# A change to a kernel

A Trainium2 kernel in raw Bass. Each change is traced through the code before it is run; then its result is given, and at the end why.

## The inputs

From the reference program:

~~~python
D_MODEL = 1024
BATCH = 1
SEQ = 512
DEPTH = 2
GRID_W = 64
CTX_LEN = 256
EPS = 1e-6
ROPE_THETA = 10000.0
Q_BLOCK = 128
A_HEADS = 8
A_NOPE = 64
A_ROPE = 32
A_V = 64
A_QK = A_NOPE + A_ROPE
KV_LORA = 256
Q_LORA = 768
A_WIDTH = A_HEADS * A_V
B_HEADS = 4
B_DK = 64
B_DV = 128
B_KW = B_HEADS * B_DK
B_WIDTH = B_HEADS * B_DV
GATE_RANK = 16
GATE_TAU = 16.0
CHUNK = 64
C_HEADS = 16
C_HD = 64
C_WIDTH = C_HEADS * C_HD
WIN_ROWS = 8
WIN_COLS = 16
EVEN_SPLITS = (Q_LORA, KV_LORA, A_ROPE, A_WIDTH, B_KW, B_KW, B_WIDTH, 2 * GATE_RANK, B_WIDTH)
EVEN_IN = sum(EVEN_SPLITS)
ODD_IN = 4 * C_WIDTH
N_EVEN = (DEPTH + 1) // 2
N_ODD = DEPTH // 2
DEPTH_2 = 4
N_MIXERS = 3
D_INNER = D_MODEL
PLE_DIM = 256
CONV_WIDTH = 3
SSM_GROUP = 16
SSM_STATE = 64
SSM_GROUPS = D_INNER // SSM_GROUP
DT_MIN = 1e-3
DT_MAX = 1e-1
RWKV_HEAD = 64
RWKV_HEADS = D_INNER // RWKV_HEAD
DECAY_LORA = 64
ICLR_LORA = 64
RWKV_GN_EPS = 64e-5
LN_EPS = 1e-5
DN_ALPHA = (2 * DEPTH_2) ** 0.25
N_RWKV = DEPTH_2 // 3
def setup_inputs(seed=0):
    out = dict(first_inputs(seed))
    for name, value in second_inputs(seed + 1).items():
        if name != "x":
            out[name + "_2"] = value
    return out
def setup_inputs(seed=0):
    import zlib
    import numpy as np
    out = dict(_drawn_inputs(seed))
    spreads = {}
    factors = {'norm_g': 4.378,
     'ada_b': 4.06,
     'ev_q_norm': 8.0,
     'ev_w_uq': 5.714,
     'ev_kv_norm': 8.0,
     'ev_q_gain': 8.0,
     'ev_k_gain': 8.0,
     'ev_gate_b': 8.0,
     'ev_gla_norm': 8.0,
     'od_q_gain': 8.0,
     'od_k_gain': 8.0,
     'od_rpb': 8.0,
     'ssm_lam_re_2': 64.0,
     'ssm_lam_im_2': 64.0,
     'ssm_log_dt_2': 64.0,
     'ssm_b_re_2': 64.0,
     'ssm_b_im_2': 64.0,
     'ssm_c_re_2': 64.0,
     'ssm_c_im_2': 64.0,
     'ssm_w_glu_2': 3.755,
     'ssm_b_glu_2': 200.0,
     'rwkv_w1_2': 8.0,
     'rwkv_w2_2': 8.0,
     'rwkv_a0_2': 8.0,
     'rwkv_a1_2': 8.0,
     'rwkv_a2_2': 8.0,
     'rwkv_k_k_2': 8.0,
     'rwkv_k_a_2': 8.0,
     'rwkv_lnx_g_2': 8.0,
     'rwkv_lnx_b_2': 64.0,
     'ln_b_2': 2.851}
    for name, (base, spread) in spreads.items():
        noise = np.random.default_rng([zlib.crc32(name.encode()), seed]).standard_normal(out[name].shape)
        drawn = base * np.exp(spread * noise) if base else spread * noise
        out[name] = jnp.asarray(drawn.astype(out[name].dtype))
    for name, factor in factors.items():
        out[name] = (out[name] * factor).astype(out[name].dtype)
    return out
~~~

## The kernel

This version passes the check below. Parts that the changes do not touch are left out, as marked.

~~~python
from contextlib import ExitStack
import concourse.bass as bass
from concourse import mybir
F32 = mybir.dt.float32
FR = mybir.dt.float32r
ALU = mybir.AluOpType
ACT = mybir.ActivationFunctionType
AX = mybir.AxisListType.X
P = 128
D = 1024
KT = D // P
SEQ, CTX = 512, 256
TOK = SEQ + CTX
# ... lines 14 to 32 left out
        self.sem, self.base = sem, 0
    def rise(self, n):
        self.base += n
    def next(self):
        self.base += 1
        return self.base
class Core:
    def __init__(self, nc, ctx):
# ... lines 41 to 45 left out
        self.dve_step, self.act_step, self.pool_step = (Count(self.sem(n)) for n in ("vector_step", "scalar_step", "gpsimd_step"))
# ... lines 47 to 80 left out
def products(K, name, units, beside=None, before=None, load=None):
    nc = K.nc
    base = K.first.get(name, 0)
# ... lines 84 to 94 left out
    with nc.Block() as block:
# ... lines 96 to 114 left out
        def _(dve):
# ... lines 116 to 121 left out
            if beside:
                beside(dve)
# ... lines 124 to 130 left out
        def _(sp):
            if load:
                sp.dma_start(*load).then_inc(loaded.sem, 16)
# ... lines 134 to 136 left out
            if load:
                sp.wait_ge(loaded.sem, loaded.base + 16)
    if load:
# ... lines 140 to 143 left out
def dense(K, name, src, groups, n_out, finish, kt=KT, m=P, beside=None, load=None, on_pool=None):
    nc = K.nc
    base = K.first[name]
# ... lines 147 to 150 left out
    through = [sum(len(x) for x in of[:e]) for e in range(n_out)]
# ... lines 152 to 160 left out
    with ExitStack() as ctx:
# ... lines 162 to 166 left out
        with nc.Block() as block:
# ... lines 168 to 185 left out
            def _(dve):
                def weights(e):
# ... lines 188 to 190 left out
                    dve.tensor_tensor(wl[:, e % 2, :, :], columns_of(e), wh[:, e % 2, :, :].bitcast(F32), ALU.subtract).then_inc(w_low.sem, 1)
                weights(0)
                for n, (k, g) in enumerate(inputs):
                    dve.wait_ge(x_high.sem, x_high.base + n + 1)
                    dve.tensor_tensor(xl[:, k, span(g)], src(k, g), xh[:, k, span(g)].bitcast(F32), ALU.subtract).then_inc(x_low.sem, 1)
                late = beside
# ... lines 197 to 227 left out
            def _(sp):
                if load:
                    sp.dma_start(*load).then_inc(loaded.sem, 16)
# ... lines 231 to 233 left out
                if load:
                    sp.wait_ge(loaded.sem, loaded.base + 16)
    if load:
# ... lines 237 to 244 left out
def norms(K, items, ones, scale, eps, apply, kind="rms", buffers=None):
# ... lines 246 to 251 left out
    with ExitStack() as ctx:
# ... lines 253 to 257 left out
        with nc.Block() as block:
            @block.scalar
            def _(act):
                def take_root(i):
# ... lines 262 to 267 left out
                    else:
                        nc.scalar.activation(root[0:rows, i % 2, 0:n], K.psum[0:rows, i % 2, 0:n], ACT.Sqrt,
                                             bias=eps[0:rows, :], scale=scale).then_inc(root_done.sem, 1)
# ... lines 271 to 312 left out
def head_norms(K, B, items, rows, per, scale, eps, apply, kind="rms", before=None):
# ... lines 314 to 317 left out
    order = [[it for it in items if it[1] == g] for g in groups]
    last = [sum(len(o) for o in order[:n + 1]) for n in range(len(order))]
    every = [it for o in order for it in o]
    select = "pick2" if per == 2 else "pick1"
    with ExitStack() as ctx:
# ... lines 323 to 328 left out
        with nc.Block() as block:
            @block.scalar
            def _(act):
# ... lines 332 to 335 left out
                for n, g in enumerate(groups):
# ... lines 337 to 339 left out
                    else:
                        nc.scalar.activation(root[:, n, 0:g[1]], K.psum[0:32, n, 0:g[1]], ACT.Sqrt, bias=eps[0:32, :],
                                             scale=scale).then_inc(root_done.sem, 1)
            @block.tensor
            def _(pe):
                i = 0
                for n, o in enumerate(order):
# ... lines 347 to 352 left out
                for n, o in enumerate(order):
# ... lines 354 to 364 left out
            def _(dve):
# ... lines 366 to 369 left out
                for n, g in enumerate(groups):
# ... lines 371 to 380 left out
                    dve.tensor_tensor(split[32:64, n, 0:g[1]], x, high.bitcast(F32), ALU.subtract).then_inc(root_used.sem, 1)
# ... lines 382 to 398 left out
def shape_constants():
# ... lines 400 to 417 left out
    out = [("ident", np.eye(P)), ("ones", np.ones((P, P))), ("ones64", same(i, 64)),
# ... lines 419 to 424 left out
           ("eps", np.stack([np.full(P, EPS), np.full(P, LN_EPS), np.full(P, GN_EPS), np.full(P, 1.5707963), np.full(P, 1.0)], 1))]
# ... lines 426 to 472 left out
def one_engine(K, engine, program):
    with K.nc.Block() as block:
        {"vector": block.vector, "scalar": block.scalar, "gpsimd": block.gpsimd}[engine](program)
# ... lines 476 to 479 left out
def act_to(nc, dst, func):
    def f(eng, _, ps):
        return nc.scalar.activation(dst, ps, func)
    return f
# ... lines 484 to 494 left out
def modulation(K, B, layer):
    nc = K.nc
    name = f"modulation{layer}"
    base, n_tiles, half = K.first[name], 6, KT // 2
    pieces = [(t, h) for t in range(n_tiles) for h in range(2)]
    high, low, used, row_done, summed = (K.count(n) for n in (
        "weights_high", "weights_low", "product_done", "scalar_part", "sum_done"))
    prepared = K.count("setup_ready")
    with ExitStack() as ctx:
# ... lines 504 to 507 left out
        with nc.Block() as block:
# ... lines 509 to 522 left out
            def _(dve):
# ... lines 524 to 526 left out
                dve.tensor_tensor(cond[:, :, 2:4], B.scond[:, :, :], cond[:, :, 0:2].bitcast(F32), ALU.subtract).then_inc(prepared.sem, 1)
                for i, (t, h) in enumerate(pieces):
# ... lines 529 to 531 left out
                    dve.tensor_tensor(wl[:, i % 2, :, :], K.slot(base + t)[:, h * half:(h + 1) * half, :], wh[:, i % 2, :, :].bitcast(F32),
                                      ALU.subtract).then_inc(low.sem, 1)
                dve.wait_ge(summed.sem, summed.base + 1)
                bias = B.col("ada_b")[:, 24 * layer:24 * layer + 24].unsqueeze(2).to_broadcast([P, 24, 2])
                dve.tensor_tensor(B.mod[:, layer, :, :], K.psum[:, 7, 0:48].rearrange("p (c z) -> p c z", z=2), bias, ALU.add)
            @block.tensor
            def _(pe):
                pe.wait_ge(prepared.sem, prepared.base + 3)
                for i, (t, h) in enumerate(pieces):
                    pe.wait_ge(low.sem, low.base + i + 1)
# ... lines 542 to 553 left out
            def _(sp):
                for t in range(n_tiles):
                    sp.wait_ge(low.sem, low.base + 2 * (t + 1))
                    K.send_weights(sp, base + t + RING)
    for c in (high, low, used):
# ... lines 559 to 562 left out
class Buffers:
    pass
def setup(K, B, A):
    nc = K.nc
    loaded, x_in = K.count("setup_loaded"), K.count("activations_loaded")
    with nc.Block() as block:
        @block.sync
        def _(sp):
            sp.dma_start(B.cols[:, :], A["columns"]).then_inc(loaded.sem, 16)
            sp.dma_start(B.consts[:, :], A["constants"]).then_inc(loaded.sem, 16)
            sp.dma_start(B.X[:, :, :], A["x"].rearrange("(k p) t -> p k t", p=P)).then_inc(x_in.sem, 16)
            sp.dma_start(B.XC[:, :, :], A["ctx"].rearrange("(k p) t -> p k t", p=P)).then_inc(x_in.sem, 16)
            for n in range(RING):
                K.send_weights(sp, n)
            sp.wait_ge(loaded.sem, loaded.base + 32)
            sp.wait_ge(x_in.sem, x_in.base + 32)
        @block.scalar
        def _(act):
            act.wait_ge(loaded.sem, loaded.base + 32)
            nc.scalar.activation(B.scond.rearrange("p k c -> p (k c)"), B.col("cond"), ACT.Silu)
    loaded.rise(32)
    x_in.rise(32)
def normed(K, B, H):
    def apply(dve, r, g):
        for k in range(KT):
            i = dve.tensor_tensor(H[:, k, span(g)], B.x(k, g), r, ALU.mult)
        return i
    norms(K, [([B.x(k, g) for k in range(KT)], g) for g in (LAT, CTXG)], B.const("ones"), 1.0 / D, B.eps(0), apply)
def modulated(K, B, layer, H):
    nc = K.nc
    gains = K.count("vector_part")
    with nc.Block() as block:
        @block.vector
        def _(dve):
            for c in (1, 0):
                dve.scalar_tensor_tensor(B.gain[:, :, c], B.mod[:, layer, 8:16, c], 1.0, B.col("norm_g")[:, 8 * layer:8 * layer + 8],
                                         ALU.add, ALU.mult).then_inc(gains.sem, 1)
            dve.wait_ge(gains.sem, gains.base + 2)
            for k in range(KT):
                x = H[:, k, span(LAT)]
                dve.tensor_scalar(x, x, B.gain[:, k, 0:1], B.mod[:, layer, k, 0:1], ALU.mult, ALU.add)
        @block.scalar
        def _(act):
            act.wait_ge(gains.sem, gains.base + 1)
            for k in range(KT):
                x = H[:, k, span(CTXG)]
                nc.scalar.activation(x, x, ACT.Identity, scale=B.gain[:, k, 1:2], bias=B.mod[:, layer, k, 1:2])
    gains.rise(2)
def gla(K, B, ctx, H, A):
    nc = K.nc
    zb = K.sb(ctx, "gla_out", [P, B_HEADS, TOK])
    with ExitStack() as tmp:
        big = K.sb(tmp, "gla_state", [P, 8 * TOK])
        gq = big[:, 0:2 * TOK].rearrange("p (j t) -> p j t", j=2)
        gk = big[:, 2 * TOK:4 * TOK].rearrange("p (j t) -> p j t", j=2)
        bs = big[:, 4 * TOK:6 * TOK].rearrange("p (j t) -> p j t", j=2)
        ex = big[:, 6 * TOK:8 * TOK].rearrange("p (j t) -> p j t", j=2)
        st = big[:, :].rearrange("p (z j c e) -> p z j c e", z=2, j=2, c=NCH)
        lr = big[0:32, 4 * TOK:5 * TOK]
        gw = big[0:32, 5 * TOK:5 * TOK + 512].rearrange("p (z c) -> p z c", z=2)
        def take(e, g):
            if e < 4:
                return "vector", copy_to((gq if e < 2 else gk)[:, e % 2, span(g)])
            return "scalar", act_to(nc, zb[:, e - 4, span(g)], ACT.Silu)
        dense(K, "gla_qkz", lambda k, g: H[:, k, span(g)], (LAT, CTXG), 8, take)
        gv = K.sb(tmp, "gla_v", [P, TOK // P, 512])
        units = []
        for t in range(TOK // P):
            units.append((0, 0, P, 512, lambda w, t=t: [(H[:, k, t * P:(t + 1) * P], w[:, k, :]) for k in range(KT)],
                          "vector", copy_to(gv[:, t, :])))
        for g in (LAT, CTXG):
            units.append((1, 0, 32, g[1], lambda w, g=g: [(w[:, k, :], H[:, k, span(g)]) for k in range(KT)], "scalar", act_to(nc, lr[:, span(g)], ACT.Copy)))
        products(K, "gla_v", units)
        go = K.sb(tmp, "gla_kd", [P, 4, TOK])
# ... lines 637 to 642 stand in the diff
            @block.gpsimd
            def _(pool):
                nc.gpsimd.memset(gw[:, :, :], 0.0).then_inc(cleared.sem, 1)
            @block.sync
            def _(sp):
                sp.wait_ge(cleared.sem, cleared.base + 1)
                for z in range(2):
                    sp.dma_start(gw[16 * z:16 * z + 16, z, :], A["ev_gate_w"][0, z]).then_inc(loaded.sem, 16)
            @block.tensor
            def _(pe):
                pe.wait_ge(loaded.sem, loaded.base + 32)
                for i in range(4):
                    z, j = i // 2, i % 2
                    for n, g in enumerate((LAT, CTXG)):
                        nc.tensor.matmul(K.psum[:, 2 * i + n, 0:g[1]], gw[:, z, j * P:(j + 1) * P], lr[:, span(g)], start=True,
                                         stop=True).then_inc(logits.sem, 1)
            @block.scalar
            def _(act):
                for i in range(4):
                    act.wait_ge(logits.sem, logits.base + 2 * i + 2)
# ... lines 663 to 682 stand in the diff
        a1.rise(8)
        v1.rise(4)
        with nc.Block() as block:
            @block.vector
            def _(dve):
                for i in range(4):
                    z, j = i // 2, i % 2
                    g, b = gl[:, i, :], bs[:, i % 2, :]
                    qt, kt, kd = (x[:, j, :] for x in dirs[z])
                    if i >= 2:
                        dve.wait_ge(a1.sem, a1.base + 3 * i - 3)
                    dve.tensor_scalar(g, g, 1.0 / TAU, None, ALU.mult).then_inc(K.dve_step.sem, 1)
                    dve.wait_ge(K.dve_step.sem, K.dve_step.next())
                    dve.tensor_tensor_scan(b, B.const("restart"), g, 0.0, ALU.mult, ALU.add).then_inc(K.dve_step.sem, 1)
                    dve.wait_ge(K.dve_step.sem, K.dve_step.next())
                    bc = b.rearrange("p (c t) -> p c t", t=CH)
                    gc = g.rearrange("p (c t) -> p c t", t=CH)
                    dve.tensor_copy(decay[:, z, j, :], bc[:, :, CH - 1]).then_inc(K.dve_step.sem, 1)
                    dve.wait_ge(K.dve_step.sem, K.dve_step.next())
                    total = decay[:, z, j, :].unsqueeze(2).to_broadcast([P, NCH, CH])
                    if z == 1:
                        dve.tensor_tensor(bc, total, bc, ALU.subtract).then_inc(K.dve_step.sem, 1)
                        dve.wait_ge(K.dve_step.sem, K.dve_step.next())
                        dve.tensor_tensor(b, b, g, ALU.add).then_inc(K.dve_step.sem, 1)
                        dve.wait_ge(K.dve_step.sem, K.dve_step.next())
                    dve.tensor_tensor(gc, total, bc, ALU.subtract).then_inc(v1.sem, 1)
                    dve.wait_ge(a1.sem, a1.base + 3 * i + 3)
                    dve.scalar_tensor_tensor(qt, gq[:, j, :], float(B_DK) ** -0.5, qt, ALU.mult, ALU.mult)
                    dve.tensor_tensor(kt, gk[:, j, :], kt, ALU.mult)
                    dve.tensor_tensor(kd, gk[:, j, :], kd, ALU.mult)
            @block.scalar
            def _(act):
                for i in range(4):
                    z, j = i // 2, i % 2
                    qt, kt, kd = (x[:, j, :] for x in dirs[z])
                    act.wait_ge(v1.sem, v1.base + i + 1)
                    nc.scalar.activation(qt, bs[:, i % 2, :], ACT.Exp).then_inc(a1.sem, 1)
                    nc.scalar.activation(kt, bs[:, i % 2, :], ACT.Exp, scale=-1.0).then_inc(a1.sem, 1)
                    nc.scalar.activation(kd, gl[:, i, :], ACT.Exp).then_inc(a1.sem, 1)
                nc.scalar.activation(decay.rearrange("p z j c -> p (z j c)"), decay.rearrange("p z j c -> p (z j c)"), ACT.Exp)
        a1.rise(12)
        v1.rise(4)
        kdT = gl.rearrange("p a t -> p (a t)").rearrange("p (z t c) -> p z t c", z=2, c=256)
        units = []
        for z in range(2):
            for j in range(2):
                for t in range(TOK // P):
                    units.append((None, 0, P, P, lambda w, z=z, j=j, t=t: ("T", dirs[z][2][:, j, t * P:(t + 1) * P], B.const("ident")),
                                  ("vector", "scalar")[t % 2], (copy_to if t % 2 == 0 else lambda d: act_to(nc, d, ACT.Copy))(kdT[:, z, t, j * P:(j + 1) * P])))
        products(K, "", units)
        order = [[8, 9, 10, 11] + list(range(8)), [11, 10, 9, 8] + list(range(7, -1, -1))]
        sum_done, state_done = K.count("product_done"), K.count("vector_freed")
        work = [(n, z, j) for n in range(NCH - 1) for z in range(2) for j in range(2)]
        with nc.Block() as block:
            @block.tensor
            def _(pe):
                for i, (n, z, j) in enumerate(work):
                    if i >= 8:
                        pe.wait_ge(state_done.sem, state_done.base + i - 7)
                    c = order[z][n]
                    r = slice(CH * (c % 2), CH * (c % 2) + CH)
                    for h in range(2):
                        mm = nc.tensor.matmul(K.psum[CH * h:CH * h + CH, i % 8, 0:B_DV], kdT[r, z, c // 2, j * P + CH * h:j * P + CH * h + CH],
                                              gv[r, c // 2, (2 * j + h) * B_DV:(2 * j + h + 1) * B_DV], start=True, stop=True)
                    mm.then_inc(sum_done.sem, 1)
            @block.vector
            def _(dve):
                for z in range(2):
                    i = dve.memset(st[:, z, :, order[z][0], :], 0.0)
                i.then_inc(K.dve_step.sem, 1)
                dve.wait_ge(K.dve_step.sem, K.dve_step.next())
                for i, (n, z, j) in enumerate(work):
                    c, nxt = order[z][n], order[z][n + 1]
                    dve.wait_ge(sum_done.sem, sum_done.base + i + 1)
                    if i >= 4:
                        dve.wait_ge(state_done.sem, state_done.base + i - 3)
                    dve.scalar_tensor_tensor(st[:, z, j, nxt, :], st[:, z, j, c, :], decay[:, z, j, c:c + 1], K.psum[:, i % 8, 0:B_DV],
# ... lines 760 to 765 left out
        with nc.Block() as block:
            @block.tensor
            def _(pe):
                def score(i):
                    h, t = work[i]
                    r, j = slice(CH * (h % 2), CH * (h % 2) + CH), h // 2
                    for z in range(2):
                        if i >= 2:
                            pe.wait_ge(masked.sem, masked.base + i - 1)
                        nc.tensor.matmul(K.psum[:, 2 * (i % 2) + z, 0:P], dirs[z][1][r, j, t * P:(t + 1) * P],
                                         dirs[z][0][r, j, t * P:(t + 1) * P], start=True, stop=True).then_inc(scores.sem, 1)
                score(0)
                for i, (h, t) in enumerate(work):
# ... lines 779 to 786 left out
                    for z in range(2):
                        for c in (2 * t, 2 * t + 1):
                            s = slice(c * CH, (c + 1) * CH)
                            mm = nc.tensor.matmul(o[:, (c % 2) * CH:(c % 2 + 1) * CH], st[r, z, j, c, :], dirs[z][0][r, j, s],
# ... lines 791 to 816 left out
        head_norms(K, B, [(h, g, go[:, h, span(g)], (h, g)) for h in range(B_HEADS) for g in (LAT, CTXG)], P, 1, 1.0 / B_DV, B.eps(0), apply)
    return zb
def attention(K, B, ctx, name, n_heads, q_tiles, q_of, k_of, v_of, out_of, scale, scratch, table=None, table_src=None):
    nc = K.nc
    S, W, WT = (scratch[:, 2 * n:2 * n + 2, :] for n in range(3))
# ... lines 822 to 829 left out
    with nc.Block() as block:
# ... lines 831 to 872 left out
        def _(dve):
            def head(i):
# ... lines 875 to 877 left out
                if table is not None:
# ... lines 879 to 886 left out
                    bias = table[:, h % 2, 6 - 2 * (q0 // P):14 - 2 * (q0 // P), :].rearrange("p m c -> p (m c)")
                    dve.scalar_tensor_tensor(S[:, b, 0:BANK], ps[:, 0:BANK], scale, bias, ALU.mult, ALU.add).then_inc(K.dve_step.sem, 1)
# ... lines 889 to 891 left out
                else:
                    dve.wait_ge(scores.sem, scores.base + i + 1)
                    src, f = ps, -scale
# ... lines 895 to 926 left out
        def _(act):
            def exp(i):
# ... lines 929 to 931 left out
                if table is not None:
                    act.wait_ge(scores.sem, scores.base + i + 1)
                    nc.scalar.activation(S[:, b, BANK:TOK], ps[:, BANK:TOK], ACT.Copy, scale=scale).then_inc(copied.sem, 1)
                    src, f = S[:, b, 0:nk * P], 1.0
                else:
                    src, f = ps, scale
# ... lines 938 to 940 left out
                nc.scalar.activation(W[:, b, 0:nk * P], src, ACT.Exp, bias=m[:, b, 1:2], scale=f, accum_out=m[:, b, 2:3]).then_inc(exped.sem, 1)
# ... lines 942 to 966 left out
def mla(K, B, ctx, H, A):
# ... lines 968 to 970 left out
    with ExitStack() as tmp:
        lat = K.sb(tmp, "mla_lat", [P, 8, TOK])
        krope = K.sb(tmp, "mla_rope", [96, TOK])[64:96, :]
        def take(e, g):
            if e < 8:
                return "vector", copy_to(lat[:, e, span(g)])
            return "scalar", act_to(nc, za[:, e - 8, span(g)], ACT.Silu)
        dense(K, "mla_in", lambda k, g: H[:, k, span(g)], both, 12, take)
        products(K, "mla_rope", [(0, 64, 32, g[1], lambda w, g=g: [(w[:, k, :], H[:, k, span(g)]) for k in range(KT)], "vector",
# ... lines 980 to 985 left out
        norms(K, [([lat[:, k, span(g)] for k in range(6)], (g, 0, 6, "q_norm")) for g in both], B.const("ones"), 1.0 / Q_LORA, B.eps(0), apply)
        norms(K, [([lat[:, 6 + k, span(g)] for k in range(2)], (g, 6, 2, "kv_norm")) for g in both], B.const("ones"), 1.0 / KV_LORA, B.eps(0), apply)
        qb = H
        dense(K, "q_up", lambda k, g: lat[:, k, span(g)], both, A_HEADS, lambda h, g: (
            ("vector", copy_to(qb[0:96, h, span(g)])) if h % 2 == 0 else ("scalar", act_to(nc, qb[0:96, h, span(g)], ACT.Copy))), kt=6, m=96)
# ... lines 991 to 993 left out
        for h in range(A_HEADS):
            for g in both:
                units.append((0, 0, 64, g[1], lambda w, h=h, g=g: [(w[:, k, h * 128:h * 128 + 64], lat[:, 6 + k, span(g)]) for k in range(2)],
                              ("vector", "scalar")[h % 2], copy_to(kb[0:64, h, span(g)]) if h % 2 == 0 else act_to(nc, kb[0:64, h, span(g)], ACT.Copy)))
# ... lines 998 to 1004 left out
        products(K, "kv_up", units, before=spread)
# ... lines 1006 to 1008 left out
        head_norms(K, B, [(8 * n + h, g, x[0:96, h, span(g)], (x[0:96, h, span(g)], gain)) for n, (x, gain) in enumerate(((qb, "q_gain"), (kb, "k_gain")))
                          for h in range(A_HEADS) for g in both], 96, 1, 1.0 / A_QK, B.eps(0), apply_head)
# ... lines 1011 to 1028 left out
        products(K, "", units)
# ... lines 1030 to 1041 left out
def odd_layer(K, B, A):
    nc = K.nc
    both = (LAT, CTXG)
    with ExitStack() as ctx:
# ... lines 1046 to 1054 left out
        dense(K, "od_z", h_of, (LAT,), 8, lambda e, g: ("scalar", act_to(nc, z[:, e, :], ACT.Silu)))
# ... lines 1056 to 1058 left out
        for c in range(2):
            for t in range(TOK // P):
                units.append((c, 0, P, 512, lambda w, t=t: [(H[:, j, t * P:(t + 1) * P], w[:, j, :]) for j in range(KT)],
                              ("vector", "scalar")[t % 2], copy_to(v[:, t, c * 512:(c + 1) * 512]) if t % 2 == 0 else
                              act_to(nc, v[:, t, c * 512:(c + 1) * 512], ACT.Copy)))
        products(K, "od_v", units)
# ... lines 1065 to 1067 left out
        head_norms(K, B, [(2 * e, LAT, q[:, e, :], (q[:, e, :], "od_q_gain")) for e in range(KT)] +
                   [(16 + 2 * e, g, k[:, e, span(g)], (k[:, e, span(g)], "od_k_gain")) for e in range(KT) for g in both],
                   P, 2, 1.0 / 64, B.eps(0), apply)
        table = K.sb(tmp, "bias_table", [P, 2, 14, 64])
        rows = lambda h: slice(64 * (h % 2), 64 * (h % 2) + 64)
        attention(K, B, tmp, "od", C_HEADS, [(i * P, 0, 6) for i in range(4)], lambda h: q[rows(h), h // 2, :], lambda h: k[rows(h), h // 2, :],
                  lambda h, t: v[:, t, h * 64:(h + 1) * 64], lambda h, s: z[rows(h), h // 2, s], 0.125, H, table, A["bias"])
        tmp.close()
        add_residual(K, B, 1, "od_out", lambda k, g: z[:, k, :], (LAT,))
def conv_mixer(K, B, A, layer, G):
# ... lines 1078 to 1080 left out
    with ExitStack() as ctx:
# ... lines 1082 to 1085 left out
        one_engine(K, "vector", lambda dve: dve.memset(u[:, 0:2], 0.0))
        units = []
        for e in range(KT):
# ... lines 1089 to 1106 left out
            def take_bg(eng, _, ps, e=e):
# ... lines 1108 to 1111 left out
                return eng.tensor_tensor(G[:, e, :], acc[:, :], sz[:, e % 2, :], ALU.mult)
            units += [("vector", take_cg), ("vector", take_h), ("scalar", take_z), ("vector", take_bg)]
        dense(K, f"conv_in{layer}", lambda k, g: B.X[:, k, :], (LAT,), 4 * KT, lambda e, g: units[e])
def ssm_mixer(K, B, A, G):
    nc = K.nc
    PI2, MAGIC = 6.2831850, 12582912.0
    with ExitStack() as ctx:
        U = K.sb(ctx, "ssm_u", [P, KT, SEQ])
        Y = K.sb(ctx, "ssm_y", [P, KT, SEQ])
        dense(K, "ssm_in", lambda k, g: B.X[:, k, :], (LAT,), 16,
              lambda e, g: ("vector", copy_to(U[:, e, :])) if e < 8 else ("scalar", act_to(nc, G[:, e - 8, :], ACT.Silu)))
        NP = GROUPS // 2
        with ExitStack() as tmp:
# ... lines 1125 to 1130 left out
            loaded, a1, v1 = K.count("setup_loaded"), K.count("scalar_part"), K.count("vector_part")
            with nc.Block() as block:
# ... lines 1133 to 1141 left out
                def _(act):
                    nc.scalar.activation(dt, B.col("log_dt"), ACT.Exp).then_inc(a1.sem, 1)
                    act.wait_ge(v1.sem, v1.base + 1)
                    nc.scalar.activation(mag, xr, ACT.Exp).then_inc(a1.sem, 1)
                    act.wait_ge(v1.sem, v1.base + 2)
                    nc.scalar.activation(sn, turn, ACT.Sin, scale=PI2)
                    nc.scalar.activation(csn, t0, ACT.Sin, scale=PI2).then_inc(a1.sem, 1)
                @block.vector
                def _(dve):
                    def wrap(dst, x):
                        dve.tensor_scalar(rnd, x, MAGIC, MAGIC, ALU.add, ALU.subtract).then_inc(K.dve_step.sem, 1)
                        dve.wait_ge(K.dve_step.sem, K.dve_step.next())
                        dve.tensor_tensor(dst, x, rnd, ALU.subtract).then_inc(K.dve_step.sem, 1)
                        dve.wait_ge(K.dve_step.sem, K.dve_step.next())
                    dve.wait_ge(a1.sem, a1.base + 1)
                    dve.tensor_tensor(xr, B.col("lam_re"), dt, ALU.mult).then_inc(v1.sem, 1)
# ... lines 1158 to 1164 left out
                    dve.tensor_scalar(rnd, t1, MAGIC, MAGIC, ALU.add, ALU.subtract).then_inc(K.dve_step.sem, 1)
                    dve.wait_ge(K.dve_step.sem, K.dve_step.next())
                    dve.tensor_tensor(t0, t1, rnd, ALU.subtract).then_inc(v1.sem, 1)
                    dve.wait_ge(a1.sem, a1.base + 3)
# ... lines 1169 to 1195 left out
                    dve.tensor_tensor(t0, t0, t1, ALU.subtract).then_inc(K.dve_step.sem, 1)
# ... lines 1197 to 1205 left out
                    dve.tensor_tensor(cs[:, 0, :, :], cs[:, 0, :, :], cs[:, 1, :, :], ALU.subtract).then_inc(K.dve_step.sem, 1)
# ... lines 1207 to 1218 left out
            a1.rise(3)
            v1.rise(2)
# ... lines 1221 to 1230 left out
            with nc.Block() as block:
# ... lines 1232 to 1255 left out
                def _(pool):
                    def fraction(q):
# ... lines 1258 to 1260 left out
                        pool.tensor_tensor(ph[:, q % 2, 1, :], ph[:, q % 2, 0, :], rd[:, q % 2, :], ALU.subtract).then_inc(phases.sem, 1)
# ... lines 1262 to 1273 left out
                def _(act):
                    def turns(q):
                        if q >= 2:
                            act.wait_ge(phases.sem, phases.base + q - 1)
                        nc.scalar.activation(ph[:, q % 2, 0, :], time[:, :], ACT.Copy, scale=turn[:, q:q + 1]).then_inc(turns_made.sem, 1)
                    turns(0)
                    for q in range(NP):
# ... lines 1281 to 1292 left out
                        nc.scalar.activation(ph[:, q % 2, 2, :], ph[:, q % 2, 1, :], ACT.Abs).then_inc(K.act_step.sem, 1)
                        nc.scalar.activation(tb[:, q % 2, 0, :], ph[:, q % 2, 1, :], ACT.Sin, scale=PI2)
                        act.wait_ge(K.act_step.sem, K.act_step.next())
                        nc.scalar.activation(tb[:, q % 2, 1, :], ph[:, q % 2, 2, :], ACT.Sin, scale=-PI2, bias=B.eps(3)).then_inc(tables.sem, 1)
                @block.vector
                def _(dve):
                    def whole(q):
# ... lines 1300 to 1302 left out
                        dve.tensor_scalar(rd[:, q % 2, :], ph[:, q % 2, 0, :], MAGIC, MAGIC, ALU.add, ALU.subtract).then_inc(rounded.sem, 1)
# ... lines 1304 to 1308 left out
                    for q in range(NP):
# ... lines 1310 to 1312 left out
                        dve.wait_ge(bu_taken.sem, bu_taken.base + q + 1)
                        dve.wait_ge(tables.sem, tables.base + q + 1)
                        dve.tensor_tensor(w[:, 0, :], re, cs_, ALU.mult)
                        dve.tensor_tensor(w[:, 1, :], im, sn_, ALU.mult)
                        dve.tensor_tensor(w[:, 2, :], im, cs_, ALU.mult)
                        dve.tensor_tensor(w[:, 3, :], re, sn_, ALU.mult).then_inc(turned.sem, 1)
                        dve.wait_ge(turned.sem, turned.base + q + 1)
                        dve.tensor_tensor(w[:, 0, :], w[:, 0, :], w[:, 1, :], ALU.add)
                        dve.tensor_tensor(w[:, 2, :], w[:, 2, :], w[:, 3, :], ALU.subtract).then_inc(K.dve_step.sem, 1)
                        dve.wait_ge(K.dve_step.sem, K.dve_step.next())
                        if q >= 2:
                            dve.wait_ge(prod_p.sem, prod_p.base + q - 1)
                            dve.wait_ge(prod_v.sem, prod_v.base + q - 1)
                            dve.wait_ge(y_done.sem, y_done.base + q - 1)
                        r = mag[:, q:q + 1].to_broadcast([P, SEQ])
                        dve.tensor_tensor_scan(zz[:, q % 2, 0, :], r, w[:, 0, :], 0.0, ALU.mult, ALU.add)
                        dve.tensor_tensor_scan(zz[:, q % 2, 1, :], r, w[:, 2, :], 0.0, ALU.mult, ALU.add).then_inc(scanned.sem, 1)
                        dve.wait_ge(scanned.sem, scanned.base + q + 1)
                        dve.tensor_tensor(mm[:, q % 2, 0, :], cs_, zz[:, q % 2, 0, :], ALU.mult)
                        dve.tensor_tensor(mm[:, q % 2, 1, :], sn_, zz[:, q % 2, 1, :], ALU.mult).then_inc(prod_v.sem, 1)
                        if q % 4 == 1 and q >= 4:
                            readout(q // 4 - 1)
                    readout(NP // 4 - 1)
            for c in (bu_done, bu_taken, tables, phases, scanned, prod_v, prod_p, y_done, turned, turns_made, rounded):
                c.rise(NP)
            y_taken.rise(KT)
        B.dump("ssm_y", Y[:, :, :])
        gelued = K.count("scalar_part")
        with nc.Block() as block:
            @block.scalar
            def _(act):
                for e in range(KT):
                    nc.scalar.activation(Y[:, e, :], Y[:, e, :], ACT.Gelu_apprx_tanh).then_inc(gelued.sem, 1)
            @block.vector
            def _(dve):
                for e in range(KT):
                    dve.wait_ge(gelued.sem, gelued.base + e + 1)
                    dve.tensor_tensor(G[:, e, :], G[:, e, :], Y[:, e, :], ALU.mult)
        gelued.rise(KT)
        taken = K.count("scalar_freed")
        def sigm(e, g):
            def f(eng, _, ps):
                return nc.scalar.activation(U[:, e, :], ps, ACT.Sigmoid, bias=B.col("b_glu")[:, e:e + 1])
            return "scalar", f
        def beside(dve):
            for e in range(KT):
                dve.wait_ge(taken.sem, taken.base + e + 1)
                dve.tensor_tensor(G[:, e, :], G[:, e, :], U[:, e, :], ALU.mult)
        dense(K, "ssm_glu", lambda k, g: Y[:, k, :], (LAT,), 8, sigm, beside=beside)
def rwkv_mixer(K, B, A, G):
    nc = K.nc
    NC, HP = SEQ // CH, 4
    with ExitStack() as ctx:
        w2 = K.sb(ctx, "lora_w2", [64, 2, D])
        low = K.sb(ctx, "lora_low", [64, 2, SEQ])
        r, k, v = (K.sb(ctx, "rwkv_" + n, [P, HP, SEQ]) for n in "rkv")
        aw = K.sb(ctx, "rwkv_aw", [P, 2 * HP, SEQ])
        a, w = aw[:, 0:HP, :], aw[:, HP:2 * HP, :]
        def lerp(n, dx, xs, first=False):
            def f(dve):
                if first:
                    dve.tensor_scalar(dx[:, :, 0:1], B.X[:, :, 0:1], -1.0, None, ALU.mult).then_inc(K.dve_step.sem, 1)
                    dve.wait_ge(K.dve_step.sem, K.dve_step.next())
                    dve.tensor_tensor(dx[:, :, 1:SEQ], B.X[:, :, 0:SEQ - 1], B.X[:, :, 1:SEQ], ALU.subtract).then_inc(K.dve_step.sem, 1)
                    dve.wait_ge(K.dve_step.sem, K.dve_step.next())
                for e in range(KT):
                    c = 8 * n + e
                    dve.scalar_tensor_tensor(xs[:, e, :], dx[:, e, :], B.col("mu")[:, c:c + 1], B.X[:, e, 0:SEQ], ALU.mult, ALU.add)
            return f
        for half in range(2):
            tile0 = 4 * half
            with ExitStack() as pro:
                dx, xs = aw, K.sb(pro, "xs", [P, KT, SEQ])
                order = [4, 5, 3, 0, 1, 2] if half == 0 else [0, 1, 2]
# ... lines 1387 to 1398 stand in the diff
                        dst = (r, k, v)[n]
                        dense(K, f"rwkv_{'rkv'[n]}{half}", x, (LAT,), 4, lambda e, g, dst=dst: ("vector", copy_to(dst[:, e, :])), beside=nxt)
            units = []
            for n, (dst, bias) in enumerate(((w, "w0"), (a, "a0"))):
                for e in range(HP):
                    def f(eng, _, ps, dst=dst, bias=bias, e=e):
                        return nc.scalar.activation(dst[:, e, :], ps, ACT.Sigmoid, bias=B.col(bias)[:, tile0 + e:tile0 + e + 1])
                    c = (tile0 + e) * P
                    units.append((None, 0, P, SEQ, lambda s, n=n, c=c: [(w2[:, n, c:c + P], low[:, n, :])], "scalar", f))
            products(K, "", units)
            with ExitStack() as tmp:
                rwkv_chunks(K, B, tmp, half, r, k, v, a, w, G)
def rwkv_chunks(K, B, ctx, half, r, k, v, a, w, G):
    nc = K.nc
    NC, HP, tile0 = SEQ // CH, 4, 4 * half
    col = lambda n, e: B.col(n)[:, tile0 + e:tile0 + e + 1]
    O = K.sb(ctx, "rwkv_out", [P, HP, SEQ])
    kk = K.sb(ctx, "rwkv_kk", [P, HP, SEQ])
    pend = K.sb(ctx, "rwkv_end", [P, HP, NC])
    flat = lambda x: x.rearrange("p e t -> p (e t)")
    decay = -0.6065306597126334
    inner = ExitStack()
    ex = K.sb(inner, "rwkv_exp", [P, 3, HP, SEQ])
    scaled, summed, weighted, shifted, bonus = (K.count(x) for x in (
        "scalar_part", "vector_part", "vector_freed", "setup_ready", "product_done"))
    with nc.Block() as block:
        @block.scalar
        def _(act):
            for e in range(HP):
                nc.scalar.activation(w[:, e, :], w[:, e, :], ACT.Copy, scale=decay).then_inc(scaled.sem, 1)
            for e in range(HP):
                nc.scalar.activation(kk[:, e, :], k[:, e, :], ACT.Copy, scale=col("k_k", e)).then_inc(scaled.sem, 1)
            act.wait_ge(summed.sem, summed.base + HP)
            cum = flat(ex[:, 0, :, :])
            nc.scalar.activation(flat(ex[:, 1, :, :]), cum, ACT.Exp)
            nc.scalar.activation(flat(ex[:, 2, :, :]), cum, ACT.Exp, scale=-1.0)
            act.wait_ge(shifted.sem, shifted.base + 1)
            nc.scalar.activation(flat(w[:, :, :]), flat(w[:, :, :]), ACT.Exp)
            nc.scalar.activation(pend.rearrange("p e c -> p (e c)"), pend.rearrange("p e c -> p (e c)"), ACT.Exp)
        @block.vector
        def _(dve):
            for e in range(HP):
                dve.wait_ge(scaled.sem, scaled.base + e + 1)
                dve.tensor_tensor_scan(ex[:, 0, e, :], B.const("restart")[:, 0:SEQ], w[:, e, :], 0.0, ALU.mult, ALU.add).then_inc(summed.sem, 1)
            dve.wait_ge(summed.sem, summed.base + HP)
            dve.tensor_copy(pend[:, :, :], ex[:, 0, :, :].rearrange("p e (c t) -> p e c t", t=CH)[:, :, :, CH - 1])
            dve.tensor_tensor(flat(w[:, :, :]), flat(ex[:, 0, :, :]), flat(w[:, :, :]), ALU.subtract).then_inc(shifted.sem, 1)
            for e in range(HP):
                dve.tensor_scalar(O[:, e, :], a[:, e, :], -1.0, col("k_a", e), ALU.add, ALU.mult).then_inc(K.dve_step.sem, 1)
            K.dve_step.rise(HP)
            dve.wait_ge(K.dve_step.sem, K.dve_step.base)
            dve.wait_ge(scaled.sem, scaled.base + 2 * HP)
            for e in range(HP):
                dve.scalar_tensor_tensor(k[:, e, :], O[:, e, :], 1.0, k[:, e, :], ALU.add, ALU.mult).then_inc(K.dve_step.sem, 1)
            K.dve_step.rise(HP)
            dve.wait_ge(K.dve_step.sem, K.dve_step.base)
            for e in range(HP):
                dve.scalar_tensor_tensor(O[:, e, :], r[:, e, :], col("r_k", e), k[:, e, :], ALU.mult, ALU.mult).then_inc(weighted.sem, 1)
            for e in range(HP):
                dve.wait_ge(bonus.sem, bonus.base + e + 1)
                dve.tensor_tensor(O[:, e, :], K.psum[:, e, :], v[:, e, :], ALU.mult)
        @block.tensor
        def _(pe):
            for e in range(HP):
                pe.wait_ge(weighted.sem, weighted.base + e + 1)
                nc.tensor.matmul(K.psum[:, e, :], B.const("ones64"), O[:, e, :], start=True, stop=True).then_inc(bonus.sem, 1)
    scaled.rise(2 * HP)
    shifted.rise(1)
    for c in (summed, weighted, bonus):
        c.rise(HP)
    def scale_by_decay(dve):
        dve.tensor_tensor(flat(r[:, :, :]), flat(r[:, :, :]), flat(ex[:, 1, :, :]), ALU.mult)
        dve.tensor_tensor(flat(k[:, :, :]), flat(k[:, :, :]), flat(ex[:, 2, :, :]), ALU.mult)
        dve.tensor_tensor(flat(a[:, :, :]), flat(a[:, :, :]), flat(ex[:, 2, :, :]), ALU.mult).then_inc(K.dve_step.sem, 1)
# ... lines 1473 to 1500 left out
    def rounds(e, p):
# ... lines 1502 to 1518 left out
        return [
# ... lines 1520 to 1523 left out
            [(V_, turn, keep(t["vT"])), (V_, turn_narrow, keep(vT_narrow)), (t["Ai"], t["Bi"], keep(t["B2"])), (t["Bi"], t["Ai"], keep(t["A2"])),
             lambda dve: dve.tensor_tensor(t["R"], turn, t["Bi"], ALU.subtract)],
# ... lines 1526 to 1594 left out
    with nc.Block() as block:
# ... lines 1596 to 1618 left out
        def _(dve):
            dve.memset(Hs[:, 0, :, :], 0.0).then_inc(hs.sem, 1)
            for c in range(NC):
# ... lines 1622 to 1625 left out
                dve.scalar_tensor_tensor(Uc, bank(0), -1.0, XX[:, :, c, :], ALU.mult, ALU.subtract).then_inc(ud.sem, 1)
# ... lines 1627 to 1643 left out
    def readout(dve, rinv, e):
        x, g = kk[:, e, :], G[:, tile0 + e, :]
# ... lines 1646 to 1650 left out
    head_norms(K, B, [(2 * e, LAT, kk[:, e, :], e) for e in range(HP)], P, 2, 1.0 / CH, B.eps(2), readout)
def center(K, B, items, ones, scale, mean):
# ... lines 1653 to 1655 left out
    for n, (srcs, dsts) in enumerate(items):
        def f(eng, _, ps, n=n, srcs=srcs, dsts=dsts):
            if n:
                eng.wait_ge(freed.sem, freed.base + n)
            eng.tensor_scalar(mean, ps, scale, None, ALU.mult).then_inc(K.dve_step.sem, 1)
            eng.wait_ge(K.dve_step.sem, K.dve_step.next())
            for x, y in zip(srcs, dsts):
                i = eng.tensor_tensor(y, x, mean, ALU.subtract)
            return i
        units.append((None, 0, P, SEQ, lambda w, srcs=srcs: [(ones, x) for x in srcs], "vector", f))
    products(K, "", units)
def second_layer(K, B, A, layer):
    nc = K.nc
    with ExitStack() as ctx:
        G = K.sb(ctx, "mixer_gated", [P, KT, SEQ])
        (conv_mixer, ssm_mixer, rwkv_mixer)[layer % 3](*((K, B, A, layer, G) if layer % 3 == 0 else (K, B, A, G)))
        B.dump(f"G{layer}", G[:, :, :])
# ... lines 1673 to 1677 left out
        dense(K, f"mix_out{layer}", lambda k, g: G[:, k, :], (LAT,), 8, add,
              load=(pT[:, :, :], A["p"][layer].rearrange("(k p) t -> p k t", p=P)))
        B.dump(f"rm{layer}", B.X[:, :, :])
        taken = K.count("scalar_freed")
        products(K, f"ple_p{layer}", linear_units([0], 2, pT, (LAT,), lambda e, g: ("vector", copy_to(pp[:, e, :])), width=8))
        def sigm(e, g):
            return "scalar", act_to(nc, G[:, e, :], ACT.Sigmoid)
        added = K.count("vector_part")
        def beside(dve):
            for e in range(KT):
                dve.wait_ge(taken.sem, taken.base + e + 1)
                dve.tensor_tensor(pp[:, e, :], pp[:, e, :], G[:, e, :], ALU.mult).then_inc(K.dve_step.sem, 1)
# ... lines 1690 to 1699 left out
        dense(K, f"ple_g{layer}", lambda k, g: B.X[:, k, :], (LAT,), 8, sigm, beside=beside, on_pool=total)
# ... lines 1701 to 1703 left out
def layer_norm(K, B, layer, y, total, mean):
# ... lines 1705 to 1707 left out
    with ExitStack() as ctx:
        sq, root = K.sb(ctx, "squares", [P, 4, SEQ]), K.sb(ctx, "roots", [P, SEQ])
        with nc.Block() as block:
# ... lines 1711 to 1717 left out
            def _(dve):
# ... lines 1719 to 1721 left out
                for e in range(KT):
                    dve.tensor_tensor(y[:, e, :], y[:, e, :], mean, ALU.subtract).then_inc(centered.sem, 1)
# ... lines 1724 to 1731 left out
            def _(act):
# ... lines 1733 to 1738 left out
                nc.scalar.activation(root[:, :], K.psum[:, 1, :], ACT.Sqrt, bias=B.eps(1), scale=1.0 / D).then_inc(root_done.sem, 1)
                for e in range(KT):
                    act.wait_ge(scaled.sem, scaled.base + e + 1)
                    nc.scalar.activation(B.X[:, e, :], B.X[:, e, :], ACT.Identity, bias=B.col("ln_b")[:, 8 * layer + e:8 * layer + e + 1])
# ... lines 1743 to 1746 left out
def program(nc, A, out, stop=99, dumps=None):
    dumps = dumps or {}
    with ExitStack() as ctx:
        K, B = Core(nc, ctx), Buffers()
        where_c, n_c = columns()
        where_k, packed, _ = shape_constants()
        B.X = K.sb(ctx, "residual", [P, KT, SEQ])
        B.cols = K.sb(ctx, "columns", [P, n_c])
        B.consts = K.sb(ctx, "constants", [P, packed.shape[1]])
        B.col = lambda n: B.cols[:, where_c[n][0]:where_c[n][0] + where_c[n][1]]
        B.const = lambda n: B.consts[:, where_k[n][0]:where_k[n][0] + where_k[n][1]]
        B.eps = lambda i: B.const("eps")[:, i:i + 1]
        B.x = lambda k, g: B.X[:, k, :] if g == LAT else B.XC[:, k, :]
# ... lines 1760 to 1768 left out
        B.dump = dump
# ... lines 1770 to 1798 left out
def host_layout(inputs):
# ... lines 1800 to 1823 left out
    out["bias"] = np.ascontiguousarray(t.reshape(C_HEADS, P, 14 * 64))
# ... lines 1825 to 1837 left out
WEIGHTS = ("ada_w", "ev_w_in", "ev_w_uq", "ev_w_ukv", "ev_gate_w", "ev_w_out", "od_w_in", "od_w_out", "conv_w_in_2", "conv_w_out_2",
           "ssm_w_in_2", "ssm_w_glu_2", "ssm_w_out_2", "rwkv_w_rkvz_2", "rwkv_w1_2", "rwkv_w2_2", "rwkv_a1_2", "rwkv_a2_2", "rwkv_w_out_2",
           "ple_proj_2", "ple_gate_2")
def kernel(**inputs):
# ... lines 1842 to 1847 left out
    A = {n: nc.dram_tensor(f"{n}_dram", a.shape, F32, kind="ExternalInput").ap() for n, a in host.items()}
# ... lines 1849 to 1852 left out
~~~

## The check

Each version is built for the chip and then run in the instruction-level simulator with its race detector on. The run must end, and the outputs must be finite and agree with the reference within bounds. A version can fail by a data race, a semaphore race, a deadlock, NaN or inf, wrong values, a read of memory that it has not written, or a refusal by the build. The simulator fills memory that was never written with NaN and refuses most reads of bytes that still belong to an earlier tile. The race detector takes semaphore waits and drains, with what follows from them, as order. Queue order serves between TensorE's matmuls and transposes, except in the row-tile case below; on another engine it does not order a compute instruction's write after an earlier compute instruction's read, whatever the distance. It also counts as data races, when nothing orders them, two engines on one PSUM bank and 32-partition quadrant, reads included; two matmuls from different row tiles of one tiling mode into one bank and quadrant; and two Pool instructions in which different Q7 cores both read or both write the same 16 partitions, the cores being counted from each operand's start partition. A wait on an engine's compute instruction covers its earlier compute instructions. Most reads of SBUF or PSUM bytes last written under another tensor's name are refused, padding included.

## Change 1, to the kernel above

~~~diff
--- before.py
+++ after.py
@@ -637,6 +637,7 @@
         dirs = [[K.sb(tmp, f"gla_{n}{z}", [P, 2, TOK]) for n in ("qt", "kt")] + [go[:, 2 * z:2 * z + 2, :]] for z in range(2)]
         decay = K.sb(tmp, "gla_decay", [P, 2, 2, NCH])
         gl = K.sb(tmp, "gla_g", [P, 4, TOK])
+        small = lambda i: dirs[i // 2][0][:, i % 2, :]
         loaded, cleared = K.count("setup_loaded"), K.count("setup_ready")
         logits, lg_used, a1, v1 = (K.count(x) for x in ("product_done", "vector_freed", "scalar_part", "vector_part"))
         with nc.Block() as block:
@@ -663,20 +664,21 @@
                     ps = K.psum[:, 2 * i:2 * i + 2, :].rearrange("p b n -> p (b n)")[:, 0:TOK]
                     bias = B.col("gate_b")[:, i:i + 1]
                     nc.scalar.activation(gl[:, i, :], ps, ACT.Identity, bias=bias).then_inc(a1.sem, 1)
-                    if i >= 1:
-                        act.wait_ge(v1.sem, v1.base + i)
-                    nc.scalar.activation(ex[:, 0, :], ps, ACT.Abs, bias=bias).then_inc(K.act_step.sem, 1)
+                    nc.scalar.activation(small(i), ps, ACT.Abs, bias=bias).then_inc(K.act_step.sem, 1)
                     act.wait_ge(K.act_step.sem, K.act_step.next())
-                    nc.scalar.activation(ex[:, 0, :], ex[:, 0, :], ACT.Exp, scale=-1.0).then_inc(K.act_step.sem, 1)
-                    act.wait_ge(K.act_step.sem, K.act_step.next())
-                    nc.scalar.activation(ex[:, 1, :], ex[:, 0, :], ACT.Ln, bias=B.eps(4)).then_inc(a1.sem, 1)
+                    nc.scalar.activation(small(i), small(i), ACT.Exp, scale=-1.0).then_inc(K.act_step.sem, 1)
+                act.wait_ge(K.act_step.sem, K.act_step.next())
+                for i in range(4):
+                    nc.scalar.activation(small(i), small(i), ACT.Ln, bias=B.eps(4)).then_inc(a1.sem, 1)
             @block.vector
             def _(dve):
                 for i in range(4):
-                    dve.wait_ge(a1.sem, a1.base + 2 * i + 2)
-                    dve.tensor_scalar(gl[:, i, :], gl[:, i, :], 0.0, None, ALU.min).then_inc(K.dve_step.sem, 1)
-                    dve.wait_ge(K.dve_step.sem, K.dve_step.next())
-                    dve.tensor_tensor(gl[:, i, :], gl[:, i, :], ex[:, 1, :], ALU.subtract).then_inc(v1.sem, 1)
+                    dve.wait_ge(a1.sem, a1.base + i + 1)
+                    dve.tensor_scalar(gl[:, i, :], gl[:, i, :], 0.0, None, ALU.min).then_inc(v1.sem, 1)
+                dve.wait_ge(v1.sem, v1.base + 4)
+                for i in range(4):
+                    dve.wait_ge(a1.sem, a1.base + 4 + i + 1)
+                    dve.tensor_tensor(gl[:, i, :], gl[:, i, :], small(i), ALU.subtract)
         loaded.rise(32)
         cleared.rise(1)
         logits.rise(8)
@@ -1387,12 +1389,12 @@
                 one_engine(K, "vector", lerp(order[0], dx, xs, True))
                 for i, n in enumerate(order):
                     x = lambda k, g: xs[:, k, :]
-                    nxt = lerp(order[i + 1], dx, xs) if i + 1 < len(order) else None
+                    nxt = lerp(order[i + 1], dx, G if order[i + 1] == 5 else xs) if i + 1 < len(order) else None
                     if n >= 4:
                         j, name, func = n - 4, ("rwkv_w", "rwkv_a")[n - 4], (ACT.Tanh, ACT.Copy)[n - 4]
-                        products(K, name, [(0, 0, 64, SEQ, lambda s: [(s[:, c, :], xs[:, c, :]) for c in range(KT)], "scalar",
-                                            act_to(nc, low[:, j, :], func))], load=(w2[:, j, :], A[("rwkv_w2_2", "rwkv_a2_2")[j]][0]))
-                        one_engine(K, "vector", nxt)
+                        products(K, name, [(0, 0, 64, SEQ, lambda s, j=j: [(s[:, c, :], (xs, G)[j][:, c, :]) for c in range(KT)], "scalar",
+                                            act_to(nc, low[:, j, :], func))], beside=nxt,
+                                 load=(w2[:, j, :], A[("rwkv_w2_2", "rwkv_a2_2")[j]][0]))
                     elif n == 3:
                         dense(K, "rwkv_z", x, (LAT,), 8, lambda e, g: ("scalar", act_to(nc, G[:, e, :], ACT.Silu)), beside=nxt)
                     else:
~~~

### Trace

1. The diff, hunk by hunk.
   - Hunk 1 adds `small(i) = dirs[i // 2][0][:, i % 2, :]`, slices of `gla_qt0` and `gla_qt1`, `[P, TOK]` each.
   - Hunk 2, scalar: `Abs` and `Exp` go to `small(i)` instead of `ex`; the `v1` wait goes; the wait after `Exp` moves behind the loop; four `Ln` form a loop of their own, with `a1`.
   - Hunk 2, vector: four `min` raise `v1`, one wait on 4, then four subtracts wait on `a1` base + 5 to + 8.
   - Hunk 3: `lerp` number 5 writes `G`; the `rwkv_a` product reads `G`; `nxt` runs as `beside` inside `products` instead of in a block of its own.

2. Hunk 1, storage. For i = 0, 1, 2, 3 the slices are qt0[0], qt0[1], qt1[0], qt1[1], four disjoint places. The first writer under these names is `Abs`, before any read. The later block's `Exp` into `qt` starts after this block ends. No new space is taken.

3. Hunk 2, PSUM. Product i writes banks 2i and 2i+1, and the scalar engine waits for `logits.base + 2 * i + 2` before it reads them. For i = 0 that is +2, both matmuls of pair 0; for i = 3 it is +8, the last. PE is then in other banks or finished. Identity and Abs both read on one engine, so no bank is shared by two engines at once.

4. Hunk 2, `a1` and `v1`. Identity raises `a1` to +1 to +4 in issue order, and the `Ln` loop raises it to +5 to +8. The vector engine waits for +1, +2, +3, +4 before each `min`, and then `4 + i + 1`: +5 for i = 0, +8 for i = 3. The sum of 8 matches `a1.rise(8)`. Four `min` raise `v1` to +4, which `dve.wait_ge(v1.sem, v1.base + 4)` meets and `v1.rise(4)` records. Each subtract follows its `min` and its `Ln`. The last subtract carries no increment, but the block ends behind it. These counts close.

5. Hunk 2, `K.act_step`. The printed class gives `next` as `self.base += 1` and returns it. Call the base S on entry. Each trip has two increments: `Abs` with `.then_inc(K.act_step.sem, 1)` and `Exp` with `.then_inc(K.act_step.sem, 1)`. Each trip has only one `next()`, between the two. One more `next()` stands after the loop.
   - Trip 0: Abs(0) makes S+1; the wait asks for S+1; Exp(0) makes S+2.
   - Trip 1: Abs(1) makes S+3; the wait asks for S+2.
   - Trip 2: Abs(2) makes S+5; the wait asks for S+3.
   - Trip 3: Abs(3) makes S+7; the wait asks for S+4.
   - After the loop: Exp(3) makes S+8; the wait asks for S+5.
   In the old code two waits matched two increments per trip, so the base kept up.

6. Does the wait in trip 1 still cover Abs(1)? The value S+2 is reached by Exp(0), which stands before Abs(1) in the queue. Exp(1), `nc.scalar.activation(small(i), small(i), ACT.Exp, scale=-1.0)`, reads and overwrites `small(1)`, which Abs(1) writes. The wait proves only that Exp(0) is complete. Abs(1) may still be in flight.

7. Could another wait order the pair? On the scalar engine the only other wait in the loop is `act.wait_ge(logits.sem, ...)`, raised by matmuls that wait for `loaded` alone, so nothing comes back from the scalar engine through it; it also stands before Abs(1). The removed `act.wait_ge(v1.sem, v1.base + i)` would also have stood before Abs. No drain is printed between the two. The Trainium skill says, on its VectorE page, that the flush after an instruction does not make a same-engine read-after-write safe, and it gives a ScalarE accumulator output used as the next op's `scale` as a case read stale. So Abs(1) to Exp(1) has no order.

8. The tail. Ln(0) reads what Exp(0) wrote at S+2, and the wait for S+5 covers it. Ln(1) needs Exp(1) at S+4, also covered. Ln(2) needs Exp(2) at S+6 and Ln(3) needs Exp(3) at S+8; S+5 shows neither. Two more unordered pairs stand here, besides trips 2 and 3 themselves.

9. Is this instead a wait that different increments can meet? All raises of `act_step` in this block come from one engine, in queue order, so S+2 is always Exp(0)'s increment. Each wait has one fixed meaning; it simply names too early an instruction. The base leaves the block three short (S+5 against S+8), and no printed line raises it by 3. Later users such as the ssm tables' `act.wait_ge(K.act_step.sem, K.act_step.next())` would then also pass early. That adds further unordered accesses and no stall, since every threshold is too low.

10. Hunk 3, half 0, order `[4, 5, 3, 0, 1, 2]`. Trip 0 (n = 4): PE reads `xs`, and `beside` writes `G` with lerp 5 from `dx` and `B.X`. Trip 1 (n = 5, j = 1): PE reads `G`, filled in the earlier block, and `beside` writes `xs` with lerp 3; PE no longer reads `xs`. Trip 2 (n = 3): dense reads `xs`, and its scalar takes overwrite `G`, whose last reader finished in the previous block. Half 1 has no n of 4 or more, and 5 is not in its order, so `G` stays whole there.

11. Does binding `j=j` pick the right tile? `(xs, G)[j]` gives `xs` for `rwkv_w` and `G` for `rwkv_a`, matching the destinations of the lerps. The units' takes are scalar ones into `low`, `beside` touches no PSUM, and both sources are SBUF operands of shape `[P, SEQ]`. This hunk closes on the printed lines; the inside of `products` is left out in part.

12. Weighing. The rwkv rearrangement holds, and so do the `a1` and `v1` counts. The `act_step` count does not: from trip 1 each `Exp` follows its `Abs` on the same buffer with a wait already satisfied by an older increment, whatever the schedule. The thresholds are reachable, so no stall comes first, and no operand looks illegal. The forecast is a data race on `small(1)` between Abs(1) and Exp(1) on the scalar engine.

Verdict before the run: it fails with a data race (chance of passing: 3 in 100).

### Result

The version failed with a data race.

~~~text
RaceCondition: Single-core race (core 0)
READ(gla_qt0_25) without proper synchronization with prior op WRITE(gla_qt0_25) which is Activation instruction #84, but this READ is only synchronized with Activation instructions through #82.
Prior Instruction I-1188 : ACT Activation out=[dt.float32@gla_qt0_25_set+768:[[1536, 128], [1, 768]]] in=[dt.float32@psum_set+1024:[[4096, 128], [1, 768]], dt.float32@columns_2_set+91:[[428, 128], [1, 1]], 1, 0] func=ActivationFunctionType.Abs  update:S[scalar_step]++1
Current Instruction I-1190 : ACT Activation wait:S[scalar_step]>=2 out=[dt.float32@gla_qt0_25_set+768:[[1536, 128], [1, 768]]] in=[dt.float32@gla_qt0_25_set+768:[[1536, 128], [1, 768]], 0, -1, 0] func=ActivationFunctionType.Exp  update:S[scalar_step]++1
~~~

## Trying a fix

Steps 5 to 7 found this fault: `Exp` I-1190 waits for `scalar_step` 2, one increment short of `Abs` I-1188 on `gla_qt0_25` offset 768. Each trip must count both increments; a `rise(1)` behind each `Exp` also cures the tail of step 8.

~~~diff
--- before.py
+++ after.py
@@ -668,5 +668,6 @@
                     act.wait_ge(K.act_step.sem, K.act_step.next())
                     nc.scalar.activation(small(i), small(i), ACT.Exp, scale=-1.0).then_inc(K.act_step.sem, 1)
-                act.wait_ge(K.act_step.sem, K.act_step.next())
+                    K.act_step.rise(1)
+                act.wait_ge(K.act_step.sem, K.act_step.base)
                 for i in range(4):
                     nc.scalar.activation(small(i), small(i), ACT.Ln, bias=B.eps(4)).then_inc(a1.sem, 1)
~~~

From base S, trip i now waits for S+2i+1, which `Abs(i)` supplies, and the wait before the `Ln` loop asks for S+8, supplied by `Exp(3)`. The base leaves at S+8, so later users agree with the semaphore. No threshold exceeds the increments issued before it, so no stall arises, and no space is added. The remaining risk is the rwkv hunk: the inside of `products` is left out in part, and a race there would have been hidden. Chance of passing: 90 in 100.

The patched version passed the check.

The count above gives all eight increments, and the run reports no race; the patched version was not run on a chip. The patch cures the fault and gives up nothing of the change: `Ln` keeps its own loop. "Each trip must count both increments" is too strong: with the four `Abs` in a loop of their own, then an `Exp` loop with one `next()` per trip, a single `rise(4)` before the last wait would also serve. The rwkv hunk passed with the rest, not tested alone.

## Why change 1 failed

On the scalar engine a read after a write needs a drain between them or a wait that the writer, or a compute instruction behind it, must complete to meet; queue order alone does not serve. The rule comes from the check. In the starting kernel a second `next()` after `Exp` kept the base equal to the increments.

The Trainium skill's VectorE page measures such stale reads on trn2, one with a ScalarE accumulator output; no chip run of this tile pair is printed, so harm on a chip is possible but not shown.

The trace in hindsight. Steps 5 and 6 decided it, and both hold: two increments against one `next()` per trip, and the wait for S+2 met by Exp(0).

The `rise(1)` in each trip of the patched version also removes the late pairs of step 8, Exp(2) to Ln(2) and Exp(3) to Ln(3), and the shortfall in step 9; none of these was reported separately.

Step 9 says that every threshold is too low, but trip 0's S+1 is exact, as step 5 has it; no threshold is out of reach, so there is still no stall. Its early passing of later waits was not reached in the failing run. Step 11 rested on left-out lines of `products`; the rwkv hunk is unchanged in the patched version, which passed, and that settles the doubt for the simulator.

To carry over. When a change adds, drops or moves a step-semaphore wait or its increment, recount the increments against the `next()` calls and rises, and name which instruction supplies each awaited value, above all from the second trip of a loop on.
